# A change to a kernel

A Trainium2 kernel in raw Bass. Each change is traced through the code before it is run; then its result is given, and at the end why.

## The inputs

From the reference program:

~~~python
D_MODEL = 1024
BATCH = 1
SEQ = 1024
DEPTH = 1
DEC_BATCH = 8
DEC_SEQ = 1
PAST_LEN = 8192
PAGE_SIZE = 128
MIX_WIDTH = D_MODEL
SB_WIDTH = MIX_WIDTH // 2
SSM_WIDTH = MIX_WIDTH - SB_WIDTH
SB_HEAD_DIM = 64
SB_HEADS = SB_WIDTH // SB_HEAD_DIM
SB_BIAS_INIT = -8.0
SSM_GROUP = 16
SSM_GROUPS = SSM_WIDTH // SSM_GROUP
SSM_STATE = 64
D_FF = 2816
N_MEM = 256
X_HEADS = 4
X_HEAD_DIM = D_MODEL // X_HEADS
Q_BLOCK = 128
EPS = 1e-6
DT_MIN = 0.001
DT_MAX = 0.1
A_RE_CLIP = -1e-4
kernel_name = 'hymba_stickbreak_s5_macaron_step'
F32 = jnp.float32
~~~

The reference program's inputs, by name, type and shape:

~~~text
x_prompt: float32 [1, 1024, 1024]
x_sample: float32 [8, 1, 1024]
cache_k: float32 [1, 640, 128, 8, 64]
cache_v: float32 [1, 640, 128, 8, 64]
state_ssm_re: float32 [1, 8, 32, 64]
state_ssm_im: float32 [1, 8, 32, 64]
cache_mem_k: float32 [1, 8, 256, 4, 256]
cache_mem_v: float32 [1, 8, 256, 4, 256]
page_table: int32 [8, 64]
mem_prompt: float32 [1, 256, 1024]
g_ffn1: float32 [1, 1024]
w_ffn1_gate: float32 [1, 1024, 2816]
w_ffn1_up: float32 [1, 1024, 2816]
w_ffn1_down: float32 [1, 2816, 1024]
g_mix: float32 [1, 1024]
w_in: float32 [1, 1024, 2048]
sb_bias: float32 [1, 8]
ssm_a_re: float32 [1, 32, 64]
ssm_a_im: float32 [1, 32, 64]
ssm_log_dt: float32 [1, 32]
ssm_b_re: float32 [1, 32, 64, 16]
ssm_b_im: float32 [1, 32, 64, 16]
ssm_c_re: float32 [1, 32, 16, 64]
ssm_c_im: float32 [1, 32, 16, 64]
ssm_d: float32 [1, 512]
w_glu: float32 [1, 512, 512]
b_glu: float32 [1, 512]
g_sb_out: float32 [1, 512]
g_ssm_out: float32 [1, 512]
w_out: float32 [1, 1024, 1024]
g_xattn: float32 [1, 1024]
g_mem: float32 [1, 1024]
w_xq: float32 [1, 1024, 1024]
w_xk: float32 [1, 1024, 1024]
w_xv: float32 [1, 1024, 1024]
w_xo: float32 [1, 1024, 1024]
g_ffn2: float32 [1, 1024]
w_ffn2_gate: float32 [1, 1024, 2816]
w_ffn2_up: float32 [1, 1024, 2816]
w_ffn2_down: float32 [1, 2816, 1024]
g_final: float32 [1024]
~~~

## The kernel

This version passes the check below. Parts that the changes do not touch are left out, as marked.

~~~python
import math
from contextlib import ExitStack
import concourse.bass as bass
from concourse import mybir
from concourse.alu_op_type import AluOpType as ALU
F32 = mybir.dt.float32
F32R = mybir.dt.float32r
I32 = mybir.dt.int32
ACT = mybir.ActivationFunctionType
AX = mybir.AxisListType
ds = bass.ds
P = 128
EPS = 1e-6
KD = 8
NP = 1024
NS = 8
NT = NP + NS
D = 1024
# ... lines 19 to 21 left out
PROMPT_TILES = [(0, 512), (512, 512)]
# ... lines 23 to 26 left out
class Stream:
    def __init__(self, k, name, width=D, more=()):
        self.k, self.width = k, width
        self.slots = [k.raw[:, r] for r in range(RAW_RING)] + list(more)
        self.ring = len(self.slots)
        self.begun = name in k.landed_ahead
        self.landed = list(k.landed_ahead[name]) if self.begun else []
        self.landed += [k.sem(f"{name}_landed{r}") for r in range(len(self.landed), self.ring)]
        self.hi_done = k.sem(f"{name}_hi_done")
        self.lo_done = k.sem(f"{name}_lo_done")
# ... lines 37 to 40 left out
    def load(self, eng, n, c, src, shape=None):
        if self.begun and isinstance(n, int) and n < RAW_RING:
            return
        eng.wait_ge(self.lo_done, n + 1)
        s = self.slot(n, c)
        dst = self.slots[s][:, 0:self.width]
        if shape:
            dst = dst.rearrange("p (k m) -> p k m", k=shape)
        eng.dma_start(dst, src).then_inc(self.landed[s], 16)
# ... lines 50 to 53 left out
    def hi(self, act, n, c, turn, free=None, used=None):
        s = self.slot(n, c)
        act.wait_ge(self.landed[s], 16 * (n // self.ring + 1 if isinstance(n, int) else turn))
        if free is not None:
            act.wait_ge(free, used)
        act.activation(self.k.whi[c % W_RING][:, 0:self.width], self.slots[s][:, 0:self.width], ACT.Copy).then_inc(self.hi_done, 1)
    def lo(self, dve, n, c):
        dve.wait_ge(self.hi_done, n + 1)
        dve.tensor_tensor(self.k.wlo[c % W_RING][:, 0:self.width], self.slots[self.slot(n, c)][:, 0:self.width],
                          self.k.whi[c % W_RING][:, 0:self.width].bitcast(F32), ALU.subtract).then_inc(self.lo_done, 1)
# ... lines 64 to 80 left out
class Late:
    def __init__(self, k, name, tiles, src, gain, hi, lo, square=None, acc=None, root=None, mean=None, banks=(), blocks=KD,
                 first=1):
        self.k, self.tiles, self.src, self.gain, self.blocks, self.first_sums = k, tiles, src, gain, blocks, first
        self.has_root = root is not None
        self.hi_, self.lo_, self.square_, self.acc, self.root, self.mean_, self.banks = hi, lo, square, acc, root, mean, banks
        self.hi_done, self.lo_done, self.squared, self.added, self.summed, self.averaged, self.rooted, self.inverse = (
            k.sem(f"{name}_{s}") for s in ("hi_done", "lo_done", "squared", "added", "summed", "averaged", "rooted", "inverse"))
# ... lines 89 to 91 left out
    def count(self):
        return len(self.tiles) * self.blocks
    def hi(self, act, m):
        t, k, t0, n = self.at(m)
        act.activation(self.hi_[:, k, t0:t0 + n], self.src(k, t0, n), ACT.Copy, scale=self.gain(k)).then_inc(self.hi_done, 1)
    def lo(self, v, m):
        t, k, t0, n = self.at(m)
        v.wait_ge(self.hi_done, m + 1)
        v.scalar_tensor_tensor(out=self.lo_[:, k, t0:t0 + n], in0=self.src(k, t0, n), scalar=self.gain(k),
                               in1=self.hi_[:, k, t0:t0 + n].bitcast(F32), op0=ALU.mult, op1=ALU.subtract).then_inc(self.lo_done, 1)
    def operand(self, pe, t, k):
        pe.wait_ge(self.lo_done, t * self.blocks + k + 1)
    def squares(self, act, t):
        t0, n = self.tiles[t]
# ... lines 106 to 112 left out
    def adds(self, v, t):
# ... lines 114 to 121 left out
    def sums(self, pe, t):
        n = self.tiles[t][1]
        pe.wait_ge(self.added, (t + 1) * (self.blocks - 1))
        if t >= len(self.banks):
            pe.wait_ge(self.averaged, t - len(self.banks) + 1)
        pe.matmul(self.k.ps[self.banks[t % len(self.banks)]][:, 0:n], self.k.ones[:, :], self.acc[:, t, 0:n],
                  start=True, stop=True).then_inc(self.summed, 1)
    def roots(self, act, t):
        t0, n = self.tiles[t]
        act.wait_ge(self.summed, t + 1)
        act.activation(self.mean_[:, t, 0:n], self.k.ps[self.banks[t % len(self.banks)]][:, 0:n], ACT.Copy, scale=1.0 / (self.blocks * P),
                       bias=EPS).then_inc(self.averaged, 1)
        act.wait_ge(self.averaged, t + 1)
        act.activation(self.root[:, t0:t0 + n], self.mean_[:, t, 0:n], ACT.Abs_reciprocal_sqrt).then_inc(self.rooted, 1)
    def invert(self, v, t):
        t0, n = self.tiles[t]
# ... lines 138 to 146 left out
        t0, n = self.tiles[t]
        return self.root[:, t0:t0 + n]
class Final:
# ... lines 150 to 154 left out
    def __init__(self, k, tiles, acc, square):
        self.k, self.tiles, self.acc, self.square = k, tiles, acc, square
        self.flat = acc[:, :, :].rearrange("p t n -> p (t n)")
        self.scaled = k.place("y_T", [P, KD, NT], 0)
        self.rows = k.place("y_rows", [P, 9, D], 32.25)
        self.mean, self.root, self.step = (k.at(f"y_{n}", [P, 9]) for n in ("mean", "root", "step"))
        self.gained, self.squared, self.added, self.summed, self.averaged, self.rooted, self.inverse, self.turned, self.out_act, \
            self.out_dve, self.stored = (k.sem(f"y_{s}") for s in (
# ... lines 163 to 165 left out
    def square_of(self, act, m):
        t, k = divmod(m, KD)
        t0, n = self.tiles[t]
# ... lines 169 to 171 left out
        act.activation(self.square[:, j % 2, 0:n] if k else self.acc[:, t, 0:n], self.k.xT[:, k, t0:t0 + n], ACT.Square).then_inc(self.squared, 1)
    def gain_of(self, act, m):
        t, k = divmod(m, KD)
        t0, n = self.tiles[t]
        act.activation(self.scaled[:, k, t0:t0 + n], self.k.xT[:, k, t0:t0 + n], ACT.Copy,
                       scale=self.k.gains[:, 5, k:k + 1]).then_inc(self.gained, 1)
    def add_of(self, v, m):
# ... lines 179 to 181 left out
        if k:
# ... lines 183 to 185 left out
            v.tensor_tensor(self.acc[:, t, 0:n], self.acc[:, t, 0:n], self.square[:, j % 2, 0:n], ALU.add).then_inc(self.added, 1)
    def sums(self, pe, g):
        b, m, p = self.GROUPS[g]
        pe.wait_ge(self.added, self.TILES_BEFORE[g] * (KD - 1))
        if 0 < g < 3:
            pe.wait_ge(self.averaged, g)
        for j in range(b, b + m):
            i = pe.matmul(self.k.ps[self.SUM_BANK[g]][0:p, j:j + 1], self.flat[:, j * P:j * P + p], self.k.ones[:, 0:1], start=True, stop=True)
        i.then_inc(self.summed, 1)
    def roots(self, act, g):
        b, m, p = self.GROUPS[g]
        act.wait_ge(self.summed, g + 1)
        act.activation(self.mean[0:p, b:b + m], self.k.ps[self.SUM_BANK[g]][0:p, b:b + m], ACT.Copy, scale=1.0 / D, bias=EPS).then_inc(self.averaged, 1)
        act.wait_ge(self.averaged, g + 1)
        act.activation(self.root[0:p, b:b + m], self.mean[0:p, b:b + m], ACT.Abs_reciprocal_sqrt).then_inc(self.rooted, 1)
    def invert(self, v, g):
# ... lines 202 to 210 left out
    def turn(self, pe, b):
        p = self.rows_of(b)
        pe.wait_ge(self.gained, self.TILES_BEFORE[self.GROUP_OF[b]] * KD)
        for half in range(2):
# ... lines 215 to 220 left out
            i.then_inc(self.turned, 1)
    def out_by_act(self, act, b):
        p = self.rows_of(b)
        act.wait_ge(self.turned, 2 * b + 1)
        act.wait_ge(self.inverse, 3 * self.GROUP_OF[b] + 3)
        act.activation(self.rows[0:p, b, 0:512], self.k.ps[2 * b % self.BANKS][0:p, :], ACT.Copy, scale=self.root[0:p, b:b + 1]).then_inc(self.out_act, 1)
    def out_by_dve(self, v, b):
        p = self.rows_of(b)
        v.wait_ge(self.turned, 2 * b + 2)
# ... lines 230 to 240 left out
    def act(self, act):
        self.roots(act, 0)
        self.roots(act, 1)
        for b in range(9):
            self.out_by_act(act, b)
            if b == 3:
                self.roots(act, 2)
                self.roots(act, 3)
    def dve(self, v):
        self.invert(v, 0)
        self.invert(v, 1)
        for b in range(9):
            self.out_by_dve(v, b)
            if b == 3:
                self.invert(v, 2)
                self.invert(v, 3)
    def sp(self, sp):
        o = self.k.o
        for b in range(9):
            sp.wait_ge(self.out_act, b + 1)
            sp.wait_ge(self.out_dve, b + 1)
            dst = o["y_prompt"][b * P:(b + 1) * P, :] if b < 8 else o["y_sample"]
# ... lines 263 to 269 stand in the diff
        self.summed = k.sem(f"{name}_summed")
        self.drained = k.sem(f"{name}_drained")
        assert 6 * len(tiles) % len(banks) == 0 and (count < 12 or count % 6 >= 3)
    def bank(self, c, t):
        return self.banks[(c * len(self.tiles) + t) % len(self.banks)]
# ... lines 275 to 284 left out
    def credits_drain(self, eng):
        eng.sem_inc(self.drained, len(self.banks))
    def act(self, act, drain=None, ahead=True, beside=None):
        T = len(self.tiles)
        def hi(n, c, turn):
            self.w.hi(act, n, c, turn, self.summed, n * T + T)
        def step(n, c, turn):
            self.half = turn - 1
            if drain:
                for t, (t0, size) in enumerate(self.tiles):
                    act.wait_ge(self.summed, n * T + (t + 1 + W_RING * T))
                    drain(n, c, t, t0, size, self.bank(c, t))
            if not isinstance(n, int) or n + 3 < self.count:
                hi(n + 3, (c + 3) % 6, turn + ((c + 3) // 2 - c // 2))
            if beside:
                beside(n)
        if ahead:
            self.act_ahead(act)
        self.units(act, step)
    def weight_at(self, m):
# ... lines 305 to 311 stand in the diff
        for m in range(self.late.count()):
            if (n := self.weight_at(m)) is not None:
                self.w.hi(act, n, n, n // 2 + 1)
            self.late.hi(act, m)
        if self.late.has_root:
            for t in range(len(self.tiles)):
                self.late.squares(act, t)
# ... lines 319 to 325 stand in the diff
        self.w.lo(v, 0, 0)
        later = {self.late.count() - 4: 1, self.late.count() - 1: 2}
        for m in range(self.late.count()):
            self.late.lo(v, m)
            if m in later:
                self.w.lo(v, later[m], later[m])
        if self.late.has_root:
            for t in range(len(self.tiles)):
                self.late.adds(v, t)
    def dve(self, v, drain=None, ahead=True, beside=None):
        T = len(self.tiles)
# ... lines 337 to 343 stand in the diff
            if not isinstance(n, int) or n + 3 < self.count:
                self.w.lo(v, n + 3, (c + 3) % 6)
            if beside:
                beside(n)
        if ahead:
            self.dve_ahead(v)
        self.units(v, step)
    def pe(self, pe, beside=None):
        T = len(self.tiles)
        pe.sem_inc(self.summed, W_RING * T)
        def step(n, c, turn):
            self.w.ready(pe, n)
            for t, (t0, size) in enumerate(self.tiles):
                pe.wait_ge(self.drained, n * T + (t + 1))
# ... lines 358 to 371 stand in the diff
        self.units(pe, step)
class Timetable:
    PER_GROUP = 12
# ... lines 375 to 386 left out
        b, at = divmod(t, self.PERIOD)
# ... lines 388 to 396 left out
        b, at = divmod(t - self.VALUES - (self.PERIOD - 1), self.PERIOD)
# ... lines 398 to 406 left out
class Decode:
# ... lines 408 to 410 left out
    VR = 8
    def __init__(self, k, name):
# ... lines 413 to 438 left out
        self.sums = k.sem(f"{name}_sums")
# ... lines 440 to 446 left out
        self.stored = k.sem(f"{name}_stored")
# ... lines 448 to 463 left out
    def prepare(self, pool):
# ... lines 465 to 469 left out
        for c in range(4):
            rows = self.mask[32 * c:32 * c + 32, :]
# ... lines 472 to 569 left out
    def weigh(self, pe, n):
        b, quad = divmod(n, 16)
# ... lines 572 to 587 left out
class LastKeys:
# ... lines 589 to 594 left out
    def __init__(self, k, q, pages):
        self.k, self.q, self.pages = k, q, pages
        at = lambda name, shape, kb: k.nc.alloc_sbuf_tensor_at(name, shape, F32, offset=k.x_offset + kb * 1024)
        self.kt = at("last_kt", [P, self.KR, self.KC * 512], 0)
        self.z = at("last_z", [P, 512], 16)
        self.keys = k.a["cache_k"].rearrange("g p n -> p g n")
        self.tables_in, self.times_q, self.scored = (k.sem(f"last_{s}") for s in ("tables_in", "times_q", "scored"))
        self.k_in = [k.sem(f"last_k_in{r}") for r in range(self.KR)]
# ... lines 603 to 605 left out
    def load(self, pool, late, prepare):
# ... lines 607 to 632 left out
class LastWeights:
    PAGES = 64
    BANK = 7
    def __init__(self, k, z):
        at = lambda name, shape, kb: k.nc.alloc_sbuf_tensor_at(name, shape, F32, offset=k.x_offset + int(kb * 1024))
        self.k, self.z = k, z
        self.zb, self.e, self.later_sb = (at(f"last_{n}", [P, 512], kb) for n, kb in (("zb", 22), ("e", 24), ("later", 26)))
        self.tri, self.bias = at("last_tri", [P, P], 28), at("last_bias", [P, NS], 28.5)
        self.bias_in, self.consts, self.biased, self.kept, self.softplus_done = (
            k.sem(f"lastw_{s}") for s in ("bias_in", "consts", "biased", "kept", "softplus"))
# ... lines 643 to 669 left out
        self.sums, self.later, self.within, self.logw = (self.k.sem(f"lastw_{s}") for s in ("sums", "later", "within", "logw"))
    def page_sums(self, pe):
        pe.matmul(self.k.ps[self.BANK], self.k.ones[:, :], self.e[:, :], start=True, stop=True).then_inc(self.sums, 1)
    def later_pages(self, v):
        last = 8 * (self.PAGES - 1)
        bank = self.k.ps[self.BANK]
# ... lines 676 to 690 left out
class Values:
    VR = 16
    FIRST = Timetable.WEIGHED_HERE
    COUNT = NS - FIRST
    BANKS = (6, 7)
    def __init__(self, k, vt, w, own, mask, pages):
        self.k, self.vt, self.w, self.own, self.mask, self.pages = k, vt, w, own, mask, pages
        self.values = k.a["cache_v"].rearrange("g p n -> p g n")
        self.v_used, self.own_done, self.columns_done, self.stored, self.exped = (
            k.sem(f"late_v_{s}") for s in ("used", "own_done", "columns", "stored", "exped"))
        self.v_in = [k.sem(f"late_v_in{r}") for r in range(self.VR)]
# ... lines 702 to 704 left out
    OTHERS = range(VR, COUNT * 64)
# ... lines 706 to 709 left out
    def make_mask(pool, mask, made):
        pool.memset(mask[:, :], 1.0).then_inc(made, 1)
        for c in range(4):
            rows = mask[32 * c:32 * c + 32, :]
# ... lines 714 to 719 left out
    def load(self, eng, parity, pages):
        for n in pages[parity::2]:
            if n >= self.VR:
                eng.wait_ge(self.v_used, n // 4 - self.VR // 4 + 1)
            page = eng.value_load(self.pages[0:1, n:n + 1], min_val=0, max_val=639)
            eng.dma_start(self.vt[:, n % self.VR], self.values[:, ds(page, 1), :]).then_inc(self.v_in[n % self.VR], 16)
    def weigh(self, pe, n):
        b, quad = divmod(n, 16)
# ... lines 728 to 751 left out
class Kernel:
    def __init__(self, nc, a, o):
        self.nc, self.a, self.o = nc, a, o
        self.ctx = ExitStack()
        self.cursor = (nc.sbuf_base + 31) // 32 * 32
        self.persistent()
    def sem(self, name):
        return self.nc.alloc_semaphore(name=name)
    def at(self, name, shape, dt=F32):
# ... lines 761 to 775 left out
        self.ident = self.at("ident", [P, P])
        self.ones = self.at("ones", [P, P])
        self.gains = self.at("gains", [P, 7, KD])
        self.b_glu = self.at("b_glu", [P, 4])
        self.osT = self.at("osT", [P, 4, NS])
        self.psum = self.ctx.enter_context(nc.psum_tensor("banks", [P, 8 * 512], F32))
        self.ps = [self.psum[:, b * 512:(b + 1) * 512] for b in range(8)]
        self.arena = self.cursor
        self.ssm_angle, self.ssm_ck, self.ssm_gt, self.ssm_rot, self.ssm_early, self.ssm_states = 13, 60, 66, 210, 18, 46
# ... lines 785 to 795 left out
        self.rows_ahead = self.sem("rows_ahead")
# ... lines 797 to 815 left out
    def samples_ahead(self):
        nc, a, o, ps, place = self.nc, self.a, self.o, self.ps, self.place
# ... lines 818 to 820 left out
        self.hhi = place("a_hhi", [P, KD, NP], 0, F32R)
        self.hlo = place("a_hlo", [P, KD, NP], 32, F32R)
# ... lines 823 to 848 left out
        rows = place("a_rows", [P, 4, P], 62)
# ... lines 850 to 880 left out
        at = {item: n for n, item in enumerate(order)}
# ... lines 882 to 894 left out
        with nc.Block() as block:
# ... lines 896 to 953 left out
            def _(act):
# ... lines 955 to 966 left out
                def take(item, *moves):
                    act.wait_ge(q["turned"], at[item] + 1)
                    for out, in_ in moves:
                        ins = act.activation(out, in_, ACT.Copy)
                    ins.then_inc(q["taken"], 1)
# ... lines 972 to 979 left out
                def squares(tb):
                    act.wait_ge(xp_in[tb % 4], 16 * (tb // 4 + 1))
                    for h in range(2):
                        m = 2 * tb + h
                        if m:
                            act.wait_ge(q["p_squared"], m)
                        act.activation(unused[:, :], xp[:, tb % 4, h * 512:(h + 1) * 512], ACT.Square,
                                       accum_out=ss[:, tb, h:h + 1]).then_inc(q["p_squared"], 1)
# ... lines 988 to 1023 left out
                def hi(m):
                    t, k = divmod(m, KD)
                    act.wait_ge(q["p_scaled"], m + 1)
                    if m == 0:
                        act.wait_ge(q["stored_ck"], 32)
                        act.wait_ge(q["stored_kernels"], 48)
                    act.activation(self.hhi[:, k, t * 512:(t + 1) * 512], scaled[:, m % 2], ACT.Copy).then_inc(q["p_hi"], 1)
# ... lines 1031 to 1247 left out
                def sums(j):
                    pe.wait_ge(q["squared"], j + 1)
                    for k in range(KD):
                        i = mm(SUMS, self.ones[:, :], sq[:, k * NS:(k + 1) * NS], start=k == 0, stop=k == KD - 1)
                    i.then_inc(q["sums"], 1)
# ... lines 1253 to 1363 left out
    def ffn1(self):
        nc, a, ps = self.nc, self.a, self.ps
        self.cursor = self.arena
        name, tiles, gate, up, down = "ffn", PROMPT_TILES, a["w_ffn1_gate"], a["w_ffn1_up"], a["w_ffn1_down"]
        T, N, GROUPS, DOWNS, DR = 2, NP, FF // 256, 2 * KD, 2
        plan = Timetable()
        hhi, hlo = self.hhi, self.hlo
        self.cursor += 2 * 4 * KD * N
        ghi = self.at(f"{name}_ghi", [P, 2, N], F32R)
# ... lines 1373 to 1375 left out
        GATE, UP = (0, 1), (2, 3)
# ... lines 1377 to 1413 left out
                def load(n):
                    if n < len(units):
                        src, parts = weight_unit(n)
                        w.load(sp, n, n % 6, src, parts)
# ... lines 1418 to 1445 left out
                def hi(n):
                    w.hi(act, n, n % 6, n // 2 + 1, *(freed(n) if n >= 3 else (None, None)))
# ... lines 1448 to 1597 left out
                unit_tile("gate", 0, 0, 0)
                unit_tile("gate", 0, 0, 1)
# ... lines 1600 to 1605 left out
                            unit_tile("gate", i + 1, 0, at - 6)
# ... lines 1607 to 1612 left out
    def seven_operands(self, name):
        H, KH = NT // 2, KD // 2
        block = KH * H * 4 / 1024
        where = {"b11": (4, 5), "t2": (6, 7), "t3": (0, 1), "t4": (2, 12), "b21": (3, 8), "t1": (9, 13), "b22": (10, 11)}
        hi = [self.place(f"{name}_{x}_hi", [P, KH, H], block * h, F32R) for x, (h, _) in where.items()]
        lo = [self.place(f"{name}_{x}_lo", [P, KH, H], block * l, F32R) for x, (_, l) in where.items()]
        sums = {x: self.place(f"{name}_{x}", [P, KH, H], block * (16 if x == "t3" else l)) for x, (_, l) in where.items()}
        return hi, lo, [sums[x] for x in where], self.place(f"{name}_acc", [P, 3, 344], 14 * block)
    def seven_ahead(self, proj, gain):
        tiles = ALL_TILES
        H, KH = NT // 2, KD // 2
        B11, T2, T3, T4, _, T1, _ = range(7)
        hi, lo, total, acc = self.seven = self.seven_operands("ffn2")
        b12 = self.place("xo_next_b12", [P, KH, H], 15 * KH * H * 4 / 1024)
        square = self.place("xo_next_square", [P, 3, 344], 14 * KH * H * 4 / 1024 + 4.03125)
# ... lines 1628 to 1631 left out
        def act(eng):
            def beside(n):
# ... lines 1634 to 1647 left out
        def dve(v):
            def beside(n):
# ... lines 1650 to 1678 left out
    def ffn_by_seven(self, name, gate, up, down, gain):
        a, ps = self.a, self.ps
        tiles = ALL_TILES
        T, N = len(tiles), NT
        GROUPS = FF // 256
        TILES_DOWN = KD * T
        H, S, KH = NT // 2, NT // 4, KD // 2
# ... lines 1686 to 1690 left out
        ghi = self.at(f"{name}_ghi", [P, 2, N], F32R)
# ... lines 1692 to 1702 left out
        late = Late(self, f"{name}_n", tiles, None, None, None, None, None, acc, root, mean, [6, 7])
        final = Final(self, tiles, y_acc, y_square)
# ... lines 1705 to 1734 left out
        with self.nc.Block() as block:
# ... lines 1736 to 1749 left out
            def _(act):
# ... lines 1751 to 1789 left out
                def operand(b, src, scale=lambda k: 1.0):
# ... lines 1791 to 1847 left out
            def _(v):
                def low(i, ph, o):
                    n = 7 * ph + o
                    v.wait_ge(w_hi, i * LOS + (n + 1))
                    ins = v.tensor_tensor(half_slot(self.wlo, n), SOURCE[o], half_slot(self.whi, n).bitcast(F32), ALU.subtract)
# ... lines 1853 to 2002 left out
            def _(pe):
# ... lines 2004 to 2023 left out
                def body(i, last):
                    first = is_first(i)
# ... lines 2026 to 2069 left out
    def project_in(self):
# ... lines 2071 to 2074 left out
        hhi = self.at("in_hhi", [P, KD, NP], F32R)
        hlo = self.at("in_hlo", [P, KD, NP], F32R)
        self.cursor = self.after_qkvu - 4 * 4096
        square, acc, mean = (self.at(f"in_{n}", [P, 2, 512]) for n in ("square", "acc", "mean"))
        root = self.place("in_root", [P, NP], 128)
        late = Late(self, "in_n", PROMPT_TILES, lambda k, t0, n: self.xT[:, k, t0:t0 + n],
                    lambda k: self.gains[:, 1, k:k + 1], hhi, hlo, square, acc, root, mean, [6, 7])
# ... lines 2082 to 2085 left out
        with nc.Block() as block:
# ... lines 2087 to 2101 left out
            def _(v):
# ... lines 2103 to 2110 left out
                def beside(n):
# ... lines 2112 to 2120 left out
    def attention(self):
        nc, a, o, ps = self.nc, self.a, self.o, self.ps
        self.cursor = self.after_qkvu
        self.oT = self.at("oT", [P, 4, NT])
# ... lines 2125 to 2134 left out
        self.late_pages = self.place("s_vpages", [1, Values.COUNT * 64], 136.5, I32)
# ... lines 2136 to 2139 left out
        self.late_mask = self.place("s_vmask", [P, 512], 45.5)
# ... lines 2141 to 2147 left out
        S = {n: self.sem(f"at_{n}") for n in names}
# ... lines 2149 to 2168 left out
        with nc.Block() as block:
# ... lines 2170 to 2218 left out
            def _(act):
# ... lines 2220 to 2240 left out
                def take(item):
                    n = number[item]
                    act.wait_ge(S["turned"], n + 1)
                    if item[0] == "rows":
# ... lines 2245 to 2249 left out
                        rows = (ktm, vtm)[which]
# ... lines 2251 to 2294 left out
            def _(pe):
                def scores(s, c):
# ... lines 2297 to 2302 left out
                    for h in range(2):
                        rows = slice(h * 64, h * 64 + 64)
# ... lines 2305 to 2311 left out
                def turn(item):
                    n = number[item]
                    if n >= 2:
# ... lines 2315 to 2317 left out
                        else:
                            pe.wait_ge(S["taken"], sum(x[0] == "turn" for x in items[:n - 1]))
# ... lines 2320 to 2331 left out
                    i.then_inc(S["turned"], 1)
                def values(s):
# ... lines 2334 to 2336 left out
                    if j and qb % 4 == 0:
                        pe.wait_ge(S["out_sb"], 2 * (j - 1) + qb // 4 + 1)
                    if s == 4:
                        pe.wait_ge(last.logw, 1)
                    pe.wait_ge(S["taken"], sum(x[0] == "turn" for x in items[:number[of_step(s)[-1]] + 1]))
# ... lines 2342 to 2364 left out
    def ssm(self):
        nc, a, o, ps = self.nc, self.a, self.o, self.ps
        T, L, C, G = 16, 8, 16, 32
        XW, SW = P + 40, P + 1
        place = self.place
# ... lines 2370 to 2380 left out
        s0 = smalls[:, 304:560].rearrange("p (i b t) -> p i b t", i=2, b=NS)
        X = self.X
        t = [place(f"s_t{i}", [P, T // 2 * P], at) for i, at in enumerate((99, 103, 48, 56))]
# ... lines 2384 to 2400 stand in the diff
                 "split_lo", "gated", "scaled")
        q = {n: self.sem(f"s_{n}") for n in names}
# ... lines 2403 to 2414 stand in the diff
            def _(sp):
                sp.wait_ge(self.late_pages_in, 16)
                late_v.load(sp, 1, late_v.FIRST_PAGES)
                for i in range(2):
# ... lines 2419 to 2425 stand in the diff
                for j, dst in enumerate(("ssm_re_sample", "ssm_im_sample")):
                    sp.dma_start(o[dst].rearrange("b (t x) -> (b t) x", x=P), srows[:, 2 + j]).then_inc(q["ystores"], 16)
                sp.wait_ge(late_v.v_used, 16 * Values.COUNT - 3)
# ... lines 2429 to 2436 stand in the diff
            def _(pool):
                late_v.prepare(pool)
                late_v.load(pool, 0, late_v.OTHERS)
            @block.scalar
            def _(act):
                glu.credits_drain(act)
                def take(kind, i, out, in_, func=ACT.Copy, last=True, **kw):
                    act.wait_ge(q["quad"], number(kind, i) + 1)
                    ins = act.activation(out, in_, func, **kw)
                    if last:
                        ins.then_inc(q["taken"], 1)
                def bank(kind, i):
                    return ps[number(kind, i) % 4]
# ... lines 2450 to 2462 left out
                take("final", 0, srows[:, 2:4].rearrange("p i x -> p (i x)"), bank("final", 0)[:, 2 * P:4 * P])
                for t_ in range(1, 3):
                    self.first_half.squares(act, t_)
                for i in range(EARLY, 8):
                    take_y(i)
# ... lines 2468 to 2473 stand in the diff
                    if i == 6:
                        act.wait_ge(late_v.v_used, 16 * Values.COUNT)
                        for n in range(2):
                            glu.w.hi(act, n, n, 1)
                    take("turn", i, gT[:, :, i:NP:L], bank("turn", i).rearrange("p (k n) -> p k n", k=4))
# ... lines 2479 to 2482 left out
                act.wait_ge(q["taken"], kinds["turn"] + 9)
                act.wait_ge(q["ystores"], 64)
                for t_, (t0, n) in enumerate(ALL_TILES):
# ... lines 2486 to 2498 stand in the diff
                n_v = [0]
                def step(ins):
                    n_v[0] += 1
# ... lines 2502 to 2515 left out
                H = T // 2
# ... lines 2517 to 2519 left out
                for half in range(2):
# ... lines 2521 to 2523 left out
                    v.wait_ge(q["taken"], kinds["gsum"] + (half + 1) * H)
# ... lines 2525 to 2560 left out
                for n in range(2):
                    glu.w.lo(v, n, n)
                for t_, (t0, n) in enumerate(ALL_TILES):
                    v.wait_ge(q["split_hi"], t_ + 1)
                    v.tensor_tensor(glo[:, :, t0:t0 + n], gT[:, :, t0:t0 + n], ghi[:, :, t0:t0 + n].bitcast(F32),
# ... lines 2566 to 2577 stand in the diff
                    n = number(kind, i)
                    if n >= 4:
                        pe.wait_ge(q["taken"], n - 3)
                    return ps[n % 4]
                def done(ins):
                    ins.then_inc(q["quad"], 1)
                mm, turn = pe.matmul, pe.transpose
# ... lines 2585 to 2602 left out
                for kind in ("y", "ysample"):
                    for i in range(8):
                        if kind == "y" and i == EARLY:
                            weigh(1)
                            pe.wait_ge(q["v"], self.ssm_states)
# ... lines 2608 to 2626 left out
                            for j in range(2):
                                ins = mm(out, s[j], ck[j][r, t_, 1:steps + 1].rearrange("p k c -> p (k c)"), start=False, stop=j == 1)
                        done(ins)
                        if kind == "y" and i == 7:
# ... lines 2631 to 2636 stand in the diff
                    b = quad("turn", l)
                    for m in range(4):
                        ins = turn(b[:, m * P:(m + 1) * P], yg[:, l, m * P:(m + 1) * P], self.ident[:, :])
                    done(ins)
                b = quad("turn", 8)
                for m in range(4):
                    ins = turn(b[:, m * NS:(m + 1) * NS], ys[:, m * P:(m + 1) * P], self.ident[0:NS, 0:NS])
                done(ins)
# ... lines 2645 to 2651 stand in the diff
        for n in shape[1:]:
            size *= n
        assert off + size <= (self.ring_end if ring else self.nc.sbuf_usable_end), name
        return self.nc.alloc_sbuf_tensor_at(name, shape, dt, offset=off)
    def memory(self):
# ... lines 2657 to 2686 stand in the diff
                proj.sp(sp)
                proj.w.next_stage(sp, 16, "mix")
                sp.wait_ge(self.x_back, 16)
                for j, (name, src) in enumerate((("mem_k_prompt", mk), ("mem_v_prompt", self.mv))):
                    sp.wait_ge(out_sb, 4 * j + 4)
# ... lines 2692 to 2703 stand in the diff
                            act.wait_ge(joined, 1)
                        halves[i].squares(act, t)
                    if n in (5, 6, 7, 8):
# ... lines 2707 to 2709 left out
                for i in range(8):
                    act.wait_ge(turned, i + 1)
                    j, b, half = i // 4, i // 2 % 2, i % 2
                    act.activation((mk, self.mv)[j][:, b, half * 512:(half + 1) * 512], ps[4 + i % 4], ACT.Copy).then_inc(out_sb, 1)
            @block.vector
# ... lines 2715 to 2721 stand in the diff
                def beside(n):
                    if n in (2, 3, 4, 5):
                        i, t = NORMS[n - 2]
                        halves[i].adds(v, t)
                    if n in (7, 8, 9, 10):
# ... lines 2727 to 2730 left out
                        for k in range(4):
                            x = half.src(k, t0, size)
                            v.tensor_tensor(x, x, half.inverse_rms(t), ALU.mult).then_inc(mixed, 1)
# ... lines 2734 to 2746 stand in the diff
                        halves[i].sums(pe, t)
                proj.pe(pe, beside)
                pe.wait_ge(proj.drained, 16 + 3)
                pe.wait_ge(halves[1].averaged, 3)
                for i in range(8):
                    j, b, half = i // 4, i // 2 % 2, i % 2
                    if i >= 4:
                        pe.wait_ge(out_sb, i - 3)
# ... lines 2755 to 2757 left out
                    ins.then_inc(turned, 1)
    def add_product(self, name, weight, hi, lo, next_stage, late=None, after=None, ahead=None):
# ... lines 2760 to 2763 left out
        with nc.Block() as block:
# ... lines 2765 to 2774 left out
            def _(v):
                proj.credits_dve(v)
                proj.credits_drain(v)
                def add(n, c, t, t0, size, bank):
                    x = self.xT[:, ds(n, 1), t0:t0 + size]
                    v.tensor_tensor(x, x, self.ps[bank][:, 0:size].rearrange("p (a n) -> p a n", a=1), ALU.add).then_inc(proj.drained, 1)
# ... lines 2781 to 2784 left out
    def mix(self):
        place = self.place
        hi = place("mix_hi", [P, KD, NT], 0, F32R)
        lo = place("mix_lo", [P, KD, NT], 81, F32R)
        late = Late(self, "mix_n", ALL_TILES, lambda k, t0, n: (self.oT, self.ossm)[k // 4][:, k % 4, t0:t0 + n],
                    lambda k: self.gains[:, 6, k:k + 1], hi, lo)
        self.add_product("mix", "w_out", hi, lo, "xq", late, lambda sp: sp.wait_ge(self.memory_stored, 32))
    def cross_queries(self):
        nc, a, place = self.nc, self.a, self.place
# ... lines 2794 to 2799 left out
        square = place("x_square", [P, 2, 344], 37.25)
        late = Late(self, "x_n", ALL_TILES, lambda k, t0, n: self.xT[:, k, t0:t0 + n],
                    lambda k: self.gains[:, 2, k:k + 1], self.xhi, self.xlo, square, acc, root, mean, [6, 7])
        proj = Project(self, "xq", KD, lambda n, c, half: a["w_xq"].rearrange("(k p) n -> p k n", p=P)[:, :, ds(n * P, P)],
                       self.xhi, self.xlo, ALL_TILES, [0, 1, 2, 3, 4, 5], late=late)
        with nc.Block() as block:
# ... lines 2806 to 2812 left out
            def _(v):
                proj.credits_dve(v)
                proj.credits_drain(v)
                def drain(n, c, t, t0, size, bank):
# ... lines 2817 to 2822 left out
    def cross(self):
        nc, a, ps, place = self.nc, self.a, self.ps, self.place
        GR, HEADS, NM, SCALE = 8, 4, 256, 1.0 / 16
# ... lines 2826 to 2830 left out
        sums = place("c_sums", [P, 2, 4], 44.8)
# ... lines 2832 to 2850 left out
        with nc.Block() as block:
            @block.sync
            def _(sp):
                def load(n):
                    if n >= 4:
                        sp.wait_ge(q["reduced"], n - 3)
                    sp.dma_start(cache[:, n % 4], a["cache_mem_k"][n].rearrange("(b p) n -> p b n", p=P)).then_inc(cache_in[n % 4], 16)
                def load_v(b):
                    sp.dma_start(values[b], a["cache_mem_v"][b].rearrange("(b p) n -> p b n", p=P)).then_inc(v_in[b], 16)
                def query(n):
                    if n >= 2:
                        sp.wait_ge(q["product"], n - 1)
                    sp.dma_start(qb[:, n % 2], self.xq_dram[n:n + 1, :].to_broadcast([P, D])).then_inc(qb_in[n % 2], 16)
# ... lines 2864 to 3088 left out
~~~

## The check

Each version is built for the chip and then run in the instruction-level simulator with its race detector on. The run must end, and the outputs must be finite and agree with the reference within bounds. A version can fail by a data race, a semaphore race, a deadlock, NaN or inf, wrong values, a read of memory that it has not written, or a refusal by the build. The simulator fills memory that was never written with NaN and refuses most reads of bytes that still belong to an earlier tile. The race detector takes semaphore waits and drains, with what follows from them, as order. Queue order serves between TensorE's matmuls and transposes, except in the row-tile case below; on another engine it does not order a compute instruction's write after an earlier compute instruction's read, whatever the distance. It also counts as data races, when nothing orders them, two engines on one PSUM bank and 32-partition quadrant, reads included; two matmuls from different row tiles of one tiling mode into one bank and quadrant; and two Pool instructions in which different Q7 cores both read or both write the same 16 partitions, the cores being counted from each operand's start partition. A wait on an engine's compute instruction covers its earlier compute instructions. Most reads of SBUF or PSUM bytes last written under another tensor's name are refused, padding included.

## Change 1, to the kernel above

~~~diff
--- before.py
+++ after.py
@@ -263,7 +263,8 @@
             sp.dma_start(dst, self.rows[0:self.rows_of(b), b]).then_inc(self.stored, 16)
         sp.wait_ge(self.stored, 16 * 9)
 class Project:
-    def __init__(self, k, name, count, src, hi, lo, tiles, banks, blocks=KD, late=None, more=(), operand=None):
+    def __init__(self, k, name, count, src, hi, lo, tiles, banks, blocks=KD, late=None, more=(), operand=None, prepared=False):
+        self.prepared = prepared
         self.k, self.count, self.src, self.hi_, self.lo_, self.late, self.operand = k, count, src, hi, lo, late, operand
         self.tiles, self.banks, self.blocks = tiles, banks, blocks
         self.w = Stream(k, name, blocks * P, more)
@@ -305,7 +306,7 @@
         at = (0, 6, 12) if self.late.count() > 15 else (0, 3, 6)
         return at.index(m) if m in at else None
     def act_ahead(self, act):
-        if not self.late:
+        if not self.late or self.prepared:
             for n in range(3):
                 self.w.hi(act, n, n, n // 2 + 1)
             return
@@ -319,7 +320,7 @@
             for t in range(len(self.tiles)):
                 self.late.roots(act, t)
     def dve_ahead(self, v):
-        if not self.late:
+        if not self.late or self.prepared:
             for n in range(3):
                 self.w.lo(v, n, n)
             return
@@ -337,7 +338,7 @@
         def step(n, c, turn):
             if drain:
                 for t, (t0, size) in enumerate(self.tiles):
-                    if self.late and self.late.has_root and n == 0:
+                    if self.late and self.late.has_root and not self.prepared and n == 0:
                         self.late.invert(v, t)
                     v.wait_ge(self.summed, n * T + (t + 1 + W_RING * T))
                     drain(n, c, t, t0, size, self.bank(c, t))
@@ -358,14 +359,14 @@
                 if self.operand and n == 0:
                     self.operand(pe, t)
                 for k in range(self.blocks):
-                    if self.late and n == 0:
+                    if self.late and not self.prepared and n == 0:
                         self.late.operand(pe, t, k)
                     i = three_passes(pe, self.k.ps[self.bank(c, t)][:, 0:size],
                                      self.k.whi[c % 3][:, k * P:(k + 1) * P], self.k.wlo[c % 3][:, k * P:(k + 1) * P],
                                      self.hi_[:, k, t0:t0 + size], self.lo_[:, k, t0:t0 + size], k == 0,
                                      k == self.blocks - 1)
                 i.then_inc(self.summed, 1)
-                if self.late and self.late.has_root and n == self.late.first_sums:
+                if self.late and self.late.has_root and not self.prepared and n == self.late.first_sums:
                     self.late.sums(pe, t)
             if beside:
                 beside(n)
@@ -2384,17 +2385,22 @@
         S = [place("s_S0", [P, T, SW], 24), nc.alloc_sbuf_tensor_at("s_S1", [P, T, SW], F32, offset=self.x_offset + 22 * 1024)]
         yg = place("s_yg", [P, L, 512], 0)
         gT = place("s_gT", [P, 4, NT], 16)
-        ghi = place("s_ghi", [P, 4, NT], 33, F32R)
+        ghi = place("s_ghi", [P, 4, NT], 97.25, F32R)
         glo = place("s_glo", [P, 4, NT], 81, F32R)
         self.ossm = place("ossm", [P, 4, NT], 125.5)
-        sig = place("s_sig", [P, 2, 344], 50)
+        sig = place("s_sig", [P, 2, 344], 113.5)
         self.first_half = Late(self, "mn0", [(0, 344), (344, 344), (688, 336)], lambda k, t0, n: self.oT[:, k, t0:t0 + n], None, None,
                                None, place("s_nsquare", [P, 3, 344], 111.1875), place("s_nacc", [P, 3, 344], 107.125),
                                place("s_nroot", [P, NT], 99), place("s_nmean", [P, 3, 344], 103.0625), [4, 5], blocks=4)
-        self.m_rows = place("m_rows", [P, 2, D], 0)
+        self.m_rows = place("m_rows", [P, 2, D], 32.125)
+        mT = place("m_T", [P, KD, 256], 48.125)
+        self.m_hi, self.m_lo = place("m_hhi", [P, KD, 256], 32.125, F32R), place("m_hlo", [P, KD, 256], 116.5, F32R)
+        self.m_late = m_late = Late(self, "m_n", [(0, 256)], lambda k, t0, n: mT[:, k, t0:t0 + n], lambda k: self.gains[:, 3, k:k + 1],
+                                    self.m_hi, self.m_lo, place("m_square", [P, 2, 256], 40.25), place("m_acc", [P, 1, 256], 61.5),
+                                    place("m_root", [P, 256], 60.5), place("m_mean", [P, 1, 256], 62.5), [6])
         vw = self.late_weights
         late_v = Values(self, place("s_vt", [P, Values.VR, 512], 0, ring=True), vw,
-                        place("s_vown", [P, Values.COUNT, 512], 56), self.late_mask, self.late_pages)
+                        place("s_vown", [P, Values.COUNT, 512], 56.25), self.late_mask, self.late_pages)
         glu = Project(self, "glu", 4, lambda n, c, half: a["w_glu"].rearrange("(k p) n -> p k n", p=P)[:, :, n * P:(n + 1) * P],
                       ghi, glo, ALL_TILES, [0, 1, 2, 3, 4, 5], blocks=4, operand=lambda pe, t: pe.wait_ge(q["split_lo"], t + 1))
         names = ("ck_in", "toep_in", "quad", "taken", "v", "ystores", "split_hi",
@@ -2403,12 +2409,14 @@
         groups_of = lambda i: slice(i // 2 * 8 + i % 2, i // 2 * 8 + 8, 2)
         quads, kinds = 0, {}
         EARLY = 4
-        for kind, n in (("gsum", 16), ("y_early", EARLY), ("final", 1), ("y_late", 8 - EARLY), ("ysample", 8), ("turn", 9)):
+        for kind, n in (("gsum", 16), ("y_early", EARLY), ("final", 1), ("y_late", 8 - EARLY), ("ysample", 4), ("memory", 4), ("ysample_late", 4), ("turn", 9)):
             kinds[kind] = quads
             quads += n
         def number(kind, i):
             if kind == "y":
                 return kinds["y_early"] + i if i < EARLY else kinds["y_late"] + i - EARLY
+            if kind == "ysample" and i >= 4:
+                return kinds["ysample_late"] + i - 4
             return kinds[kind] + i
         with nc.Block() as block:
             @block.sync
@@ -2419,7 +2427,10 @@
                     sp.dma_start(ck[i][:, :, :, :].rearrange("p t k c -> p (t k c)"), self.ck_dram[i]).then_inc(q["ck_in"], 16)
                 sp.wait_ge(self.toep_kept, 16 * L)
                 sp.dma_start(toep[:, :, :].rearrange("p g n -> p (g n)"), self.toep_dram).then_inc(q["toep_in"], 16)
-                late_v.load(sp, 1, late_v.OTHERS)
+                late_v.load(sp, 1, late_v.OTHERS[0:64])
+                sp.wait_ge(q["v"], self.ssm_states)
+                sp.dma_start(self.m_rows[:, :, :], a["mem_prompt"].rearrange("(b p) n -> p b n", p=P)).then_inc(self.rows_ahead, 16)
+                late_v.load(sp, 1, late_v.OTHERS[64:])
                 sp.wait_ge(q["taken"], kinds["final"] + 1)
                 for j, dst in enumerate(("ssm_re_prompt", "ssm_im_prompt")):
                     sp.dma_start(o[dst].rearrange("g p -> (g p)").rearrange("(r x) -> r x", x=P), srows[0:T, j]).then_inc(q["ystores"], 16)
@@ -2429,8 +2440,6 @@
                 glu.sp(sp)
                 sp.wait_ge(q["taken"], kinds["turn"])
                 sp.dma_start(self.xT[:, :, :].rearrange("p k n -> p (k n)"), self.x_dram).then_inc(self.x_back, 16)
-                sp.wait_ge(q["taken"], kinds["turn"] + 9)
-                sp.dma_start(self.m_rows[:, :, :], a["mem_prompt"].rearrange("(b p) n -> p b n", p=P)).then_inc(self.rows_ahead, 16)
                 glu.w.next_stage(sp, 4, "m")
                 sp.wait_ge(q["ystores"], 64)
             @block.gpsimd
@@ -2468,6 +2477,9 @@
                 for t_ in range(3):
                     self.first_half.roots(act, t_)
                 for i in range(8):
+                    if i == 4:
+                        for j in range(4):
+                            take("memory", j, mT[:, 2 * j:2 * j + 2].rearrange("p k n -> p (k n)"), bank("memory", j))
                     take("ysample", i, ys[:, :].rearrange("p (g c) -> p g c", c=C)[:, groups_of(i)],
                          bank("ysample", i)[0:NS].rearrange("p (g n) -> p g n", g=4)[:, :, 0:C], ACT.Gelu_apprx_tanh)
                 for i in range(8):
@@ -2486,13 +2498,20 @@
                     act.activation(ghi[:, :, t0:t0 + n], gT[:, :, t0:t0 + n], ACT.Copy).then_inc(q["split_hi"], 1)
                     if t_ == 0:
                         glu.w.hi(act, 2, 2, 2)
+                for m in range(KD):
+                    m_late.hi(act, m)
+                def beside_sigmoids(n):
+                    if n == 0:
+                        m_late.squares(act, 0)
+                    if n == 2:
+                        m_late.roots(act, 0)
                 def gate(n, c, tt, t0, size, bank_):
                     m = n * 3 + tt
                     if m >= 2:
                         act.wait_ge(q["gated"], m - 1)
                     act.activation(sig[:, m % 2, 0:size], ps[bank_][:, 0:size], ACT.Sigmoid,
                                    bias=self.b_glu[:, n:n + 1]).then_inc(glu.drained, 1)
-                glu.act(act, gate, ahead=False)
+                glu.act(act, gate, ahead=False, beside=beside_sigmoids)
             @block.vector
             def _(v):
                 glu.credits_dve(v)
@@ -2566,12 +2585,21 @@
                                     ALU.subtract).then_inc(q["split_lo"], 1)
                     if t_ == 0:
                         glu.w.lo(v, 2, 2)
+                v.wait_ge(q["ystores"], 64)
+                v.wait_ge(q["taken"], kinds["turn"] + 9)
+                def beside_gate(n):
+                    if n == 0:
+                        for m in range(KD):
+                            m_late.lo(v, m)
+                        m_late.adds(v, 0)
+                    if n == 2:
+                        m_late.invert(v, 0)
                 def gated(n, c, tt_, t0, size, bank_):
                     m = n * 3 + tt_
                     v.wait_ge(glu.drained, 6 + m + 1)
                     v.tensor_tensor(self.ossm[:, n, t0:t0 + size], sig[:, m % 2, 0:size], gT[:, n, t0:t0 + size],
                                     ALU.mult).then_inc(q["gated"], 1)
-                glu.dve(v, gated, ahead=False)
+                glu.dve(v, gated, ahead=False, beside=beside_gate)
             @block.tensor
             def _(pe):
                 def quad(kind, i):
@@ -2631,6 +2659,13 @@
                             for t_ in range(3):
                                 self.first_half.sums(pe, t_)
                         weigh(2 if kind == "y" and i < EARLY else 1)
+                        if kind == "ysample" and i == 3:
+                            pe.wait_ge(self.rows_ahead, 16)
+                            for j in range(4):
+                                b = quad("memory", j)
+                                for m in range(4):
+                                    ins = turn(b[:, m * P:(m + 1) * P], self.m_rows[:, m % 2, (2 * j + m // 2) * P:(2 * j + m // 2 + 1) * P], self.ident[:, :])
+                                done(ins)
                 pe.wait_ge(q["taken"], kinds["turn"])
                 for l in range(8):
                     weigh(1)
@@ -2645,7 +2680,11 @@
                 for b in range(Values.COUNT):
                     late_v.columns(pe, b)
                 pe.wait_ge(q["taken"], kinds["turn"] + 9)
-                glu.pe(pe)
+                def sums_of_memory(n):
+                    if n == 2:
+                        pe.wait_ge(late_v.stored, Values.COUNT)
+                        m_late.sums(pe, 0)
+                glu.pe(pe, sums_of_memory)
     def place(self, name, shape, kb, dt=F32, ring=False):
         off = (self.ring_start if ring else self.arena) + int(kb * 1024) // 32 * 32
         size = 4
@@ -2657,30 +2696,23 @@
         nc, a, o, ps = self.nc, self.a, self.o, self.ps
         NM = 256
         place = self.place
-        rows = self.m_rows
-        mT = place("m_T", [P, KD, NM], 8)
-        hhi = place("m_hhi", [P, KD, NM], 16, F32R)
-        hlo = place("m_hlo", [P, KD, NM], 24, F32R)
+        hhi, hlo, late = self.m_hi, self.m_lo, self.m_late
         self.mkT = place("mkT", [P, KD, NM], 48)
-        mvT = place("m_vT", [P, KD, NM], 32)
-        mk = place("m_k", [P, 2, D], 40)
+        mvT = place("m_vT", [P, KD, NM], 16)
+        mk = place("m_k", [P, 2, D], 32.25)
         self.mv = place("mv", [P, 2, D], 56)
-        late = Late(self, "m_n", [(0, NM)], lambda k, t0, n: mT[:, k, t0:t0 + n], lambda k: self.gains[:, 3, k:k + 1], hhi, hlo,
-                    place("m_square", [P, 2, NM], 81), place("m_acc", [P, 1, NM], 83), place("m_root", [P, NM], 84),
-                    place("m_mean", [P, 1, NM], 85), [4], first=0)
-        square = place("mn_square", [P, 8, 344], 109)
+        square = place("mn_square", [P, 8, 344], 0)
         halves = [Late(self, "mns", [(NP, NS)], lambda k, t0, n: self.oT[:, k, t0:t0 + n], None, None, None,
-                       place("mns_square", [P, 4, NS], 120), place("mns_acc", [P, 1, NS], 120.25), place("mns_root", [P, NT], 92),
-                       place("mns_mean", [P, 1, NS], 120.5), [3], blocks=4),
+                       place("mns_square", [P, 4, NS], 15), place("mns_acc", [P, 1, NS], 15.25), place("mns_root", [P, NT], 92),
+                       place("mns_mean", [P, 1, NS], 15.5), [3], blocks=4),
                   Late(self, "mn1", ALL_TILES, lambda k, t0, n: self.ossm[:, k, t0:t0 + n], None, None, None, square,
                        place("mn_acc", [P, 3, 344], 100.25), place("mn_root", [P, NT], 96.125),
                        place("mn_mean", [P, 3, 344], 104.5), [5, 6, 7], blocks=4)]
         NORMS = [(1, 0), (1, 1), (1, 2), (0, 0)]
         view = lambda n: a[n].rearrange("(k p) n -> p k n", p=P)
         proj = Project(self, "m", 16, lambda n, c, half: view(("w_xk", "w_xv")[c % 2])[:, :, ds(half * P, P)],
-                       hhi, hlo, [(0, NM)], [0, 1, 2], late=late, more=[place(f"m_raw{i}", [P, D], 64 + 0 * i)[:, :] for i in range(0)] + [place(f"m_raw{i}", [P, D], at)[:, :] for i, at in enumerate((121, 86.5))])
-        mT_ps, mT_sb, turned, out_sb, joined, mixed = (
-            self.sem(f"m_{n}") for n in ("T_ps", "T_sb", "turned", "out_sb", "joined", "mixed"))
+                       hhi, hlo, [(0, NM)], [0, 1, 2], late=late, prepared=True, more=[place(f"m_raw{i}", [P, D], 64 + 0 * i)[:, :] for i in range(0)] + [place(f"m_raw{i}", [P, D], at)[:, :] for i, at in enumerate((11, 86.5))])
+        turned, out_sb, joined, mixed = (self.sem(f"m_{n}") for n in ("turned", "out_sb", "joined", "mixed"))
         with nc.Block() as block:
             @block.sync
             def _(sp):
@@ -2692,12 +2724,9 @@
                     sp.dma_start(o[name].rearrange("(b p) n -> p b n", p=P), src[:, :, :]).then_inc(self.memory_stored, 16)
             @block.scalar
             def _(act):
-                act.activation(self.oT[:, :, NP:NT], self.osT[:, :, :], ACT.Copy).then_inc(joined, 1)
-                for i in range(4):
-                    act.wait_ge(mT_ps, i + 1)
-                    act.activation(mT[:, 2 * i:2 * i + 2].rearrange("p k n -> p (k n)"), ps[4 + i], ACT.Copy).then_inc(mT_sb, 1)
-                act.wait_ge(mT_sb, 4)
                 def beside(n):
+                    if n == 0:
+                        act.activation(self.oT[:, :, NP:NT], self.osT[:, :, :], ACT.Copy).then_inc(joined, 1)
                     if n in (1, 2, 3, 4):
                         i, t = NORMS[n - 1]
                         if i == 0:
@@ -2715,7 +2744,6 @@
             def _(v):
                 proj.credits_dve(v)
                 proj.credits_drain(v)
-                v.wait_ge(mT_sb, 4)
                 def drain(n, c, t, t0, size, bank):
                     dst = (self.mkT, mvT)[n % 2]
                     v.tensor_tensor(dst[:, n // 2, :], ps[bank][:, 0:size], late.inverse_rms(0), ALU.mult).then_inc(proj.drained, 1)
@@ -2734,13 +2762,6 @@
                 proj.dve(v, drain, beside=beside)
             @block.tensor
             def _(pe):
-                pe.wait_ge(self.rows_ahead, 16)
-                for i in range(4):
-                    for m in range(4):
-                        k, b = 2 * i + m // 2, m % 2
-                        j = pe.transpose(ps[4 + i][:, m * P:(m + 1) * P], rows[:, b, k * P:(k + 1) * P], self.ident[:, :])
-                    j.then_inc(mT_ps, 1)
-                pe.wait_ge(mT_sb, 4)
                 def beside(n):
                     if n in (5, 6, 7, 8):
                         i, t = NORMS[n - 5]
~~~

### Trace

1. The diff, in its order.
 - `Project` gains `prepared`, which skips the late work in `act_ahead`, `dve_ahead`, `dve` and `pe`.
 - ssm placements: `ghi` 33 to 97.25, `sig` 50 to 113.5, `m_rows` 0 to 32.125, `vown` 56 to 56.25. `mT`, `m_hi`, `m_lo` and the m_late buffers now live in ssm, with sums in bank 6.
 - Quads: ysample is split 4 + memory 4 + ysample_late 4.
 - SP: `OTHERS` is split at 64, with the `m_rows` DMA between; the old DMA goes.
 - ACT, DVE and PE: memory takes, then m_late hi before glu, and squares, roots, lo, adds, invert and sums inside glu.
 - memory(): buffers move, the transposes and `mT_sb` waits go, and the `joined` copy moves into beside(0).

2. Quad numbering. PE order is ysample 0..3, memory 0..3, ysample 4..7, turn. ACT takes memory at `if i == 4` before ysample 4, the same order. With kinds["ysample"]=b, memory is b+4..b+7, late is b+8..b+11 and turn is b+12. `number("ysample",4)` gives b+8. Each quad waits for `taken` n-3, so its bank n%4 was emptied. Each memory quad calls `done` once and each take increments once. Every wait on `kinds["turn"]` shifts with the table.

3. Transposed data. Old code: k=2i+m//2, b=m%2. New slice: `m_rows[:, m % 2, (2*j+m//2)*P...]`, the same. Output is 4×128 fp32, one bank. `mT[:, 2j:2j+2]` holds 512 elements per partition. Legal.

4. Can the split load deadlock? Take COUNT=2, which a 4 KiB `vown` ending at 60.25 before `m_root` 60.5 would fit. `OTHERS` is range(16,128), and its first 64 are pages 16..79. SP's page 79 waits for `v_used` 79//4-4+1=16. PE must reach 16 weighs without pages 80 and up: quads 0..19 need only pages to 79. SP then waits for `v` 46, needed by PE already before late y. The `m_rows` DMA follows, and PE waits for it only after ysample 3's weigh. With at least 16 quads weighed by then, SP gets through; visible weighs alone are 8+1+4+4=17. Pages 80 and up are requested by SP without needing PE to pass the rows wait if PE needs them there. No cycle.

5. `m_rows` bytes: 32.125 to 40.125 KiB. `gT` is 16 to 32.125, S0 is 24 to 32.06, and the mask is 45.5 to 47.5. None touch. The DMA follows `v` 46, so the DVE state work and the gsum takes it waited for are done. Other residents in left-out lines cannot be tested.

6. `mT`: 48.125 to 56.125, over t[2] (48..52) and just under `vown` at 56.25. ACT writes it after PE's memory quads, which follow PE's wait for `v` 46. Whether scratch t[2] is used later stands in left-out lines.

7. `m_hi` shares `m_rows` bytes. ACT writes it after all memory quads were awaited by its takes, so PE has read the rows. ACT's wait for `taken` turn+9 also covers its own `mT` writes. DVE waits for the same count and for `hi_done`. `m_lo` at 116.5..124.5 lies clear of `sig` (ends 116.1875) and `ossm` (125.5), and DVE waits for `ystores` 64 and `taken`.

8. Does `ghi` at 97.25..113.375 meet readers? It covers `s_nroot` 99..103, `s_nmean`, `s_nacc` and part of `s_nsquare`, which DVE uses in `first_half` adds, invert and scaling. ACT's visible waits, `taken` turn+9, `ystores` 64 and `v_used` among them, do not name DVE. However, the old `ghi` (33..49.1) covered `s_vmask` at 45.5, which serves the own-value masking. If that masking runs on DVE, the passing code needed a DVE order here, and a wait covers earlier DVE instructions. Lines 2479-2482 are left out, so the edge is probable and not seen.

9. glu with beside. ACT n=0: gates 0,1,2 (gate 2 waits for `gated` 1), `hi(3)`, then squares. DVE n=0: three `gated`, `lo(3)`, eight `lo`, adds. Squares and adds alternate through `squared`/`added`; DVE waits only on what ACT has issued. PE after unit 2 waits for `added` 7 and `stored`, then sums into bank 6, outside glu's banks 0..5. ACT's roots at n=2 wait for `summed`, DVE's invert for `rooted`. The sums, roots and invert need nothing from unit 3's drains beforehand. No cycle.

10. Could `stored` come after glu? The diff shows `glu.act` ending the ACT body and `glu.dve` ending the DVE body, so a PSUM copy raising it is earlier. Its unit stands in a left-out line. The Trainium skill's page "PSUM — Partial Sum Buffer" demands guarding by bank and quadrant; `stored` for both batches serves that for bank 6, and ACT reads only after `summed`.

11. memory() bytes: `mn_square` 0..10.75, m_raw0 11..15, `mns_*` 15..15.53, `mvT` 16..24, `mk` 32.25..40.25, `mkT` 48..56, `mv` 56..64, m_raw1 86.5..90.5, roots from 92. `mk` overlaps `m_hi`, and `mv` overlaps `m_root`. ACT writes both after `turned`, and PE waits first for `proj.drained` 19, all 16 drains plus credits 3. That covers the last matmul and the last `inverse_rms` read. `mkT` overwrites `mT` only after the ssm block.

12. `mk` ends at 40.25 while its store runs into mix. `mix_hi` ends at 32.25, exactly where `mk` begins, and mix_lo starts at 81; no overlap.

13. The removed `mT_sb` waits protected buffers now finished in the previous block. `joined` is issued at n=0 and awaited before the sample squares at n=4. `prepared` drops sums, invert and operand waits, all done in ssm. No names `rows`, `mT_ps` or `mT_sb` remain in the printed text.

14. Weighing. No certain fault appears. The riskiest access is ACT's `ghi` over `s_nroot`, closed only by the order that the old overlap with the mask implies; second is `m_rows` in early bytes after `v` 46. The forecast is a pass, with a data race as the main alternative.

Verdict before the run: it passes the check (chance of passing: 66 in 100).

### Result

The version passed the check. It also gave the right result on a Trainium2 chip.

## Why change 1 passed

A near version failed with a data race:

~~~text
RaceCondition: Single-core race (core 0)
READ(m_hlo_25655) without proper synchronization with prior op WRITE(mkT_28964) which is DVE instruction #1545, but this READ is only synchronized with DVE instructions through #1543.
Prior Instruction I-29127 : DVE TensorTensor wait:S[m_summed]>=4 out=[dt.float32@mkT_28964_set:[[2048, 128], [1, 256]]] in=[dt.float32@banks_set:[[4096, 128], [1, 256]], dt.float32@m_root_25658_set:[[256, 128], [1, 256]]] op=AluOpType.mult  update:S[m_drained]++1
[cut]
~~~

From that version to this one:

~~~diff
--- before.py
+++ after.py
@@ -2395,8 +2395,8 @@
         self.m_rows = place("m_rows", [P, 2, D], 32.125)
         mT = place("m_T", [P, KD, 256], 48.125)
-        self.m_hi, self.m_lo = place("m_hhi", [P, KD, 256], 32.125, F32R), place("m_hlo", [P, KD, 256], 40.125, F32R)
+        self.m_hi, self.m_lo = place("m_hhi", [P, KD, 256], 32.125, F32R), place("m_hlo", [P, KD, 256], 116.5, F32R)
         self.m_late = m_late = Late(self, "m_n", [(0, 256)], lambda k, t0, n: mT[:, k, t0:t0 + n], lambda k: self.gains[:, 3, k:k + 1],
-                                    self.m_hi, self.m_lo, place("m_square", [P, 2, 256], 116.5), place("m_acc", [P, 1, 256], 118.5),
-                                    place("m_root", [P, 256], 60.5), place("m_mean", [P, 1, 256], 119.5), [6])
+                                    self.m_hi, self.m_lo, place("m_square", [P, 2, 256], 40.25), place("m_acc", [P, 1, 256], 61.5),
+                                    place("m_root", [P, 256], 60.5), place("m_mean", [P, 1, 256], 62.5), [6])
         vw = self.late_weights
         late_v = Values(self, place("s_vt", [P, Values.VR, 512], 0, ring=True), vw,
@@ -2700,10 +2700,10 @@
         self.mkT = place("mkT", [P, KD, NM], 48)
         mvT = place("m_vT", [P, KD, NM], 16)
-        mk = place("m_k", [P, 2, D], 24)
+        mk = place("m_k", [P, 2, D], 32.25)
         self.mv = place("mv", [P, 2, D], 56)
-        square = place("mn_square", [P, 8, 344], 109)
+        square = place("mn_square", [P, 8, 344], 0)
         halves = [Late(self, "mns", [(NP, NS)], lambda k, t0, n: self.oT[:, k, t0:t0 + n], None, None, None,
-                       place("mns_square", [P, 4, NS], 120), place("mns_acc", [P, 1, NS], 120.25), place("mns_root", [P, NT], 92),
-                       place("mns_mean", [P, 1, NS], 120.5), [3], blocks=4),
+                       place("mns_square", [P, 4, NS], 15), place("mns_acc", [P, 1, NS], 15.25), place("mns_root", [P, NT], 92),
+                       place("mns_mean", [P, 1, NS], 15.5), [3], blocks=4),
                   Late(self, "mn1", ALL_TILES, lambda k, t0, n: self.ossm[:, k, t0:t0 + n], None, None, None, square,
                        place("mn_acc", [P, 3, 344], 100.25), place("mn_root", [P, NT], 96.125),
@@ -2712,5 +2712,5 @@
         view = lambda n: a[n].rearrange("(k p) n -> p k n", p=P)
         proj = Project(self, "m", 16, lambda n, c, half: view(("w_xk", "w_xv")[c % 2])[:, :, ds(half * P, P)],
-                       hhi, hlo, [(0, NM)], [0, 1, 2], late=late, prepared=True, more=[place(f"m_raw{i}", [P, D], 64 + 0 * i)[:, :] for i in range(0)] + [place(f"m_raw{i}", [P, D], at)[:, :] for i, at in enumerate((121, 86.5))])
+                       hhi, hlo, [(0, NM)], [0, 1, 2], late=late, prepared=True, more=[place(f"m_raw{i}", [P, D], 64 + 0 * i)[:, :] for i in range(0)] + [place(f"m_raw{i}", [P, D], at)[:, :] for i, at in enumerate((11, 86.5))])
         turned, out_sb, joined, mixed = (self.sem(f"m_{n}") for n in ("turned", "out_sb", "joined", "mixed"))
         with nc.Block() as block:
~~~

The risky place is `m_lo`, which `three_passes` reads in all 16 memory units while DVE already drains into `mkT` at 48..56 KiB.

In the near version `m_lo`'s tensor `m_hlo` sat at 40.125 and holds 8 KiB, so it ended at 48.125. Its block k=7 shared 128 bytes, 32 columns, with `mkT[:, 0]` at 48..49. The message names that pair: a DVE write of `mkT` on `m_summed` >= 4, which is 3 credits plus unit 0, against a read of `m_hlo` ordered only through DVE #1543, while the write is #1545. The reader is likely a unit 1 matmul, since the drain credits let PE start it before drain 0. A semaphore would not cure this: later units still need those values.

Here `place("m_hlo", [P, KD, 256], 116.5, F32R)` puts it at 116.5..124.5. The old neighbours left that range: `mn_square` to 0..10.75, the first `m_raw` to 11..15, the `mns_` buffers to 15..15.53, `m_square` to 40.25, `m_acc` to 61.5, `m_mean` to 62.5. `m_hi` ends at 40.125, below `mkT`. `mk` and `mv`, which overlap `m_hi` and `m_root`, are written only after `pe.wait_ge(proj.drained, 16 + 3)`.

The deciding rule, that an unordered read and write of the same bytes race, comes from the message; the overlap from the code.

The trace in hindsight. The forecast was right. Step 7 gives `m_lo` 116.5..124.5 and step 11 gives `mkT` 48..56; together they keep the two apart, but the trace never compared them or asked what unit 1 still reads while unit 0 drains. Step 11 did close the similar reuse of `m_hi` and `m_root` by `proj.drained` 19. Steps 6, 8 and 10 rested on left-out lines: later use of t[2], the DVE order before `ghi` at 97.25, and the place where `stored` is raised. Step 4's COUNT=2 was a guess. The pass settles those for the checker; the chip result shows right values only.

To carry over. When operands are prepared a stage early and then read by every unit of a projection, add up each operand's end in bytes against the buffer that the first drain writes, since later units still read the operands after that write begins.
